# A change to a kernel

A Trainium2 kernel in Tile. Each change is traced through the code before it is run; then its result is given, and at the end why.

## The inputs

From the reference program:

~~~python
D_MODEL = 1024
BATCH = 1
SEQ = 1024
DEPTH = 2
DEC_BATCH = 8
DEC_SEQ = 4
PAST_LEN = 1024
PAGE_SIZE = 128
N_BRANCH = 4
BRANCH_W = D_MODEL // 2
POOL_WINDOWS = (2, 4, 8, 16)
POOL_GROUPS = len(POOL_WINDOWS)
POOL_GC = BRANCH_W // POOL_GROUPS
POOL_BUF = max(POOL_WINDOWS) - 1
SCONV_K = 3
CCONV_K = 31
HEAD_DK = 64
HEAD_DV = 2 * HEAD_DK
N_HEADS = BRANCH_W // HEAD_DV
ATTN_SCALE = HEAD_DK ** -0.5
ROPE_THETA = 10000.0
Q_BLOCK = 128
EPS = 1e-6
IN_SIZES = (BRANCH_W, 3 * BRANCH_W, 2 * BRANCH_W, N_HEADS * 2 * HEAD_DK, N_HEADS * 2 * HEAD_DK, N_HEADS * HEAD_DV, N_BRANCH * BRANCH_W, N_BRANCH * D_MODEL)
N_IN = sum(IN_SIZES)
kernel_name = 'hybrid_pool_conv_diffattn_step'
_drawn_inputs = setup_inputs
def setup_inputs(seed: int = 0) -> dict:
    key = jax.random.key(seed)
    ks = iter(jax.random.split(key, 32))
    def nrm(shape, sc):
        return jax.random.normal(next(ks), shape, jnp.float32) * sc
    n_pages = PAST_LEN // PAGE_SIZE
    n_used = DEC_BATCH * n_pages
    n_pool = n_used + n_used // 4
    page_table = jax.random.permutation(next(ks), n_pool)[:n_used].reshape(DEC_BATCH, n_pages).astype(jnp.int32)
    return {
        'x_prompt': nrm((BATCH, SEQ, D_MODEL), 1.0),
        'x_sample': nrm((DEC_BATCH, DEC_SEQ, D_MODEL), 1.0),
        'cache_k': nrm((DEPTH, n_pool, PAGE_SIZE, N_HEADS, 2, HEAD_DK), 1.0),
        'cache_v': nrm((DEPTH, n_pool, PAGE_SIZE, N_HEADS, HEAD_DV), 1.0),
        'page_table': page_table,
        'state_pool': nrm((DEPTH, DEC_BATCH, POOL_BUF, BRANCH_W), 1.0),
        'state_sconv': nrm((DEPTH, DEC_BATCH, SCONV_K - 1, BRANCH_W), 1.0),
        'state_cconv': nrm((DEPTH, DEC_BATCH, CCONV_K - 1, BRANCH_W), 0.5),
        'c_prompt': nrm((BATCH, D_MODEL), 1.0),
        'c_sample': nrm((DEC_BATCH, D_MODEL), 1.0),
        'w_ada': nrm((DEPTH, D_MODEL, 3 * D_MODEL), 0.5 * D_MODEL ** -0.5),
        'b_ada': nrm((DEPTH, 3 * D_MODEL), 0.01),
        'g_pre': 1.0 + nrm((DEPTH, D_MODEL), 0.05),
        'g_post': 1.0 + nrm((DEPTH, D_MODEL), 0.05),
        'w_in': nrm((DEPTH, D_MODEL, N_IN), D_MODEL ** -0.5),
        'w_pool': nrm((DEPTH, POOL_GROUPS, POOL_GC, POOL_GC), POOL_GC ** -0.5),
        'pool_scale': 1.0 + nrm((DEPTH, BRANCH_W), 0.1),
        'w_sconv': nrm((DEPTH, SCONV_K, BRANCH_W), SCONV_K ** -0.5),
        'w_cconv': nrm((DEPTH, CCONV_K, BRANCH_W), CCONV_K ** -0.5),
        'b_cconv': nrm((DEPTH, BRANCH_W), 0.01),
        'g_cnorm': 1.0 + nrm((DEPTH, BRANCH_W), 0.05),
        'b_cnorm': nrm((DEPTH, BRANCH_W), 0.01),
        'lambda_qk': nrm((DEPTH, 4, HEAD_DK), 0.1),
        'g_subln': 1.0 + nrm((DEPTH, HEAD_DV), 0.05),
        'w_branch': nrm((DEPTH, N_BRANCH, BRANCH_W, D_MODEL), BRANCH_W ** -0.5),
        'w_o': nrm((DEPTH, D_MODEL, D_MODEL), D_MODEL ** -0.5),
    }
def setup_inputs(seed=0):
    import zlib
    import numpy as np
    out = dict(_drawn_inputs(seed))
    spreads = {}
    factors = {'g_post': 2.696,
     'b_cconv': 8.0,
     'g_cnorm': 6.752,
     'b_cnorm': 59.437,
     'lambda_qk': 7.467,
     'g_subln': 6.191,
     'pool_scale': 4.757}
    for name, (base, spread) in spreads.items():
        noise = np.random.default_rng([zlib.crc32(name.encode()), seed]).standard_normal(out[name].shape)
        drawn = base * np.exp(spread * noise) if base else spread * noise
        out[name] = __import__('jax').numpy.asarray(drawn.astype(out[name].dtype))
    for name, factor in factors.items():
        out[name] = (out[name] * factor).astype(out[name].dtype)
    return out
~~~

## The kernel

This version passes the check below. Parts that the changes do not touch are left out, as marked.

~~~python
import math
from collections import deque
from contextlib import ExitStack
import concourse.bass as bass
import concourse.tile as tile
from concourse import mybir
from concourse._compat import with_exitstack
F32 = mybir.dt.float32
F32R = mybir.dt.float32r
BF16 = mybir.dt.bfloat16
I32 = mybir.dt.int32
AF = mybir.ActivationFunctionType
ALU = mybir.AluOpType
AX = mybir.AxisListType
P = 128
D = 1024
SEQ = 1024
DEPTH = 2
NB = 8
NT = 4
NS = NB * NT
T = SEQ + NS
TB = T // 3
NPR = SEQ - 2 * TB
KC = D // P
HD = 64
NH = 4
PAST = 1024
PAGE = 128
NPG = PAST // PAGE
NPOOL = NB * NPG + NB * NPG // 4
EPS = 1e-6
NEG = -1e30
NREG = 48
NORM_POOL = (2, 4)
NWA = 8
LATE = (1, 1)
HALVES = range(4), range(4, 8)
DI = (4, 2)
DY = ((14, 4), (6, 4))
GST = True
NOSYNC = mybir.DependencyInfo(mybir.DependencyClass.NoSync, mybir.DependencyReason.SCHED_ONLY)
O_A, O_B, O_C, O_HB = 0, 512, 1024, 1536
O_VAL, O_GL = 2048, 2560
O_Q, O_K, O_V = 3072, 3584, 4096
O_MG, O_MRG = 4608, 6656
BR_A, BR_B, BR_C, BR_D = 0, 1, 2, 3
MERGE_ORDER = (BR_A, BR_B, BR_D, BR_C)
def layer_units():
    at = lambda o, i: ("in", o + i * P)
# ... lines 51 to 65 left out
UNITS = layer_units()
NU = len(UNITS)
assert len(set(UNITS)) == NU == 108
VEC = {}
_o = 0
for _n, _w in (("b_ada", 24), ("g_pre", 8), ("g_post", 8), ("pool_scale", 4), ("w_sconv", 12),
               ("w_cconv", 124), ("b_cconv", 4), ("g_cnorm", 4), ("b_cnorm", 4), ("g_subln", 1)):
    VEC[_n] = (_o, _w)
    _o += _w
NVEC = _o
CST = {}
_o = 0
for _n, _w in (("ident", 128), ("maskdec", 32), ("sel", 64), ("ptab", 60), ("map", 2), ("mask", 128)):
    CST[_n] = (_o, _w)
    _o += _w
NCST = _o
@with_exitstack
def step_kernel(ctx, tc, xT, wst, wada, kc, vc, ptab, stp, sts, stc, cT, vecs, wpool, lamqk, cst, rope,
                y_o, k_o, v_o, pp_o, sp_o, cp_o, ps_o, ss_o, cs_o):
    nc = tc.nc
    ve, sc, gp, te, sp = nc.vector, nc.scalar, nc.gpsimd, nc.tensor, nc.sync
    dq = sc
    class Pool:
        def __init__(self, name, side=None, bufs=1, **kw):
            self.g = tc.tile_pool(name=name, bufs=bufs, side=side, **kw)
            self.p = self.g.__enter__()
        def __call__(self, tag, *dims, rows=P, bufs=None, dt=F32):
            return self.p.tile([rows, *dims], dt, tag=tag, name=f"{tag}_t", bufs=bufs)
        def close(self):
            self.g.__exit__(None, None, None)
    LEFT, RIGHT = "left", "right"
    def R(ap):
        return ap.bitcast(F32R)
    const = Pool("const", LEFT)
    cs = const("cs", CST["mask"][0])
    identr, maskr = const("identr", P), const("maskr", P)
    vec = const("vec", DEPTH, NVEC)
    ones = const("ones", P)
    epsc = const("epsc", 1)
    scs = const("scs", KC, 32)
    modT = [const(f"modT{l}", 24, 9) for l in range(DEPTH)]
    Am = const("Am", KC, 9)
    GG = const("GG", KC, 9)
    lamt = const("lamt", 4)
    nlam = [const(f"nlam{l}", 1) for l in range(DEPTH)]
    lamrow = [const(f"lamrow{l}", 1) for l in range(DEPTH)]
    hv = const("hv", DEPTH, 14)
    pt = const.p.tile([1, NB * NPG], I32, tag="pt", name="pt_t")
    sml = const("sml", 4, 8)
    decs = const("decs", 8)
    wp = Pool("wp", LEFT)
    dram = Pool("dram", space=bass.MemoryType.DRAM)
    xmid = dram("xmid", P, KC, TB, rows=3)
    ysp = dram("ysp", 4, P, T, rows=2 * DEPTH)
    csp = dram("csp", 4, P, T, rows=DEPTH)
    psA = Pool("psA", bufs=2, space=bass.MemoryType.PSUM)
    psm = {"M": None, "i": 0}
    def mm():
        i = psm["i"]
        psm["i"] += 1
        if psm["M"] is not None and i % 5 >= 2:
            return psm["M"]("m2", 512, bufs=3)[:, 0:TB]
        return psA("mm", 512)[:, 0:TB]
    def ms(n=512):
        return psA("ms", 512)[:, 0:n]
    def cv(name, l, i=0, n=1):
        o, _ = VEC[name]
        return vec[:, l, o + i:o + i + n]
    def cc(name, rows=P):
        o, w = CST[name]
        return cs[:rows, o:o + w]
    ident = cc("ident")
    class Ring:
        def __init__(self, pool, nst, nhl):
            self.pool, self.nst, self.nhl = pool, nst, nhl
            self.q, self.fin, self.st, self.hl = [], [], {}, {}
            self.own, self.dest, self.queue = [], {}, sp
            self.nd = self.ns = 0
        def add(self, src):
            self.q.append(src)
            self.fin.append(False)
            return len(self.q) - 1
        def load(self, t):
            self.queue.dma_start(out=t, in_=self.q[self.nd])
            self.st[self.nd] = t
            self.nd += 1
        def pump(self, upto, eng=None, load=True):
            while True:
                while load and self.nd < min(len(self.q), self.ns + self.nst):
# ... lines 155 to 175 left out
        def get(self, i):
            assert i in self.hl, (i, self.ns, self.nd)
            return self.hl[i]
        def done(self, i, eng=None, ahead=2):
            self.fin[i] = True
            del self.hl[i]
            self.pump(i + ahead, eng)
    NST, NHL = 2, 3
    rmain = Ring(wp, NST, NHL)
    last_mm = [None]
    def pace(inst, on=None):
        on = on or last_mm[0]
        if on is not None:
            tc.add_manual_dep(inst.ins, on.ins.name, NOSYNC, reason="pacing")
    def gemm(out, pairs, first=True, last=True, hook=None, on=None):
        n = len(pairs)
        for i, (lh, rh) in enumerate(pairs):
            last_mm[0] = m = te.matmul(out=out, lhsT=R(lh), rhs=R(rh), start=first and i == 0, stop=last and i == n - 1)
            if on and i == 0:
                pace(m, on)
            if hook and i % 8 == 7 and i < n - 1:
                hook()
    def three(wh, wl, xh, xl, ks, c0, n):
        c = slice(c0, c0 + n)
        return [(w[:, k], x[:, k, c]) for w, x in ((wh, xh), (wl, xh), (wh, xl)) for k in ks]
    side, fill, later, nxt = deque(), deque(), deque(), deque()
    def step_side(n=1):
        for _ in range(n):
            while side:
                try:
                    next(side[0])
                    break
                except StopIteration:
                    side.popleft()
    def skip(n):
        for _ in range(n):
            yield
    def drain_side():
        while side:
            step_side()
    def step_fill(n):
        for _ in range(n):
            if fill:
                fill.popleft()[1]()
    def drain_fill(tag=None):
        while fill and (tag is None or any(t == tag for t, _ in fill)):
            fill.popleft()[1]()
    def after_item():
        while later:
            later.popleft()()
        while nxt:
            later.append(nxt.popleft())
    def flush():
        after_item()
        after_item()
    def ada_prep(ct):
        gp.memset(scs, 0.0)
        c = scs[:, :, 0:9]
        sc.activation(out=c, in_=ct, func=AF.Tanh, scale=0.5)
        ve.scalar_tensor_tensor(out=c, in0=c, scalar=1.0, in1=ct, op0=ALU.add, op1=ALU.mult)
        ve.tensor_scalar(out=c, in0=c, scalar1=0.5, scalar2=None, op0=ALU.mult)
    def ada_mm(acc, k, w):
        c = 32 * (k % 4)
        te.matmul(out=acc[c:c + 32], lhsT=scs[:, k], rhs=w, start=k < 4, stop=k >= 4)
    def ada_unit(ring, idx, kh, acc):
        parts = ring.get(idx)
        for k in range(4):
            ada_mm(acc, 4 * kh + k, parts[k // 2][:, (k % 2) * 512:(k % 2) * 512 + 512])
        ring.done(idx, ahead=3)
    def ada_close(l, n, acc, m18):
        pb = ms().rearrange("p (a b) -> p a b", b=P)
        sc.activation(out=m18, in_=acc, func=AF.Copy)
        for j in range(4):
            tr = te.transpose(out=pb[:, j], in_=m18[:, j * P:(j + 1) * P], identity=ident)
        m = modT[l][:, 4 * n:4 * n + 4]
        b = cv("b_ada", l, 4 * n, 4).unsqueeze(2).to_broadcast([P, 4, 9])
        ve.tensor_reduce(out=m, in_=pb.rearrange("p a (c r) -> p a r c", r=32)[:, :, 0:9], axis=AX.X, op=ALU.add)
        ve.tensor_tensor(out=m, in0=m, in1=b, op=ALU.add)
        return tr
    def make_A(l, k=0, n=KC):
        g = cv("g_pre", l, k, n).unsqueeze(2).to_broadcast([P, n, 9])
        ve.scalar_tensor_tensor(out=Am[:, k:k + n], in0=modT[l][:, 8 + k:8 + k + n], scalar=1.0, in1=g, op0=ALU.add, op1=ALU.mult)
    def make_G(l):
        g = cv("g_post", l, 0, 8).unsqueeze(2).to_broadcast([P, 8, 9])
        ve.tensor_tensor(out=GG, in0=modT[l][:, 16:24], in1=g, op=ALU.mult)
    def samp(m):
        return m[:, :, 1:9].unsqueeze(2).to_broadcast([P, KC, NT, NB])
    def scols(ap):
        return ap.rearrange("p k (t b) -> p k t b", b=NB)
    def npr(b):
        return TB if b < 2 else NPR
    def two(t):
        return [t[:, 0], t[:, 1]]
    def rstd_of(x, n, scale, dg, pb=None):
        w = max(w_ for w_ in (P, TB // 4, 64) if n % w_ == 0)
        m = n // w
        pc = ms(m)[:w]
        for j in range(m):
            te.matmul(out=pc[:, j:j + 1], lhsT=x[:, j * w:(j + 1) * w], rhs=ones[:, 0:1], start=True, stop=True)
        r = const("rsm", 8, bufs=2)[:w, 0:m]
        sc.activation(out=r, in_=pc, func=AF.Sqrt, bias=epsc[:w], scale=scale)
        ve.reciprocal(out=r, in_=r)
        rs = [r] if len(dg) == 1 else [const(f"rsm{i}", 8)[:w, 0:m] for i in range(2)]
        if len(dg) == 2:
            ve.tensor_copy(out=R(rs[0]), in_=r)
            ve.tensor_tensor(out=R(rs[1]), in0=r, in1=rs[0], op=ALU.subtract)
        cast = R if len(dg) == 2 else lambda ap: ap
        for r, d in zip(rs, dg):
            d = d[:w].rearrange("p (j t) -> p j t", t=w)
            ve.tensor_tensor(out=cast(d), in0=ident[:w, :w].unsqueeze(1).to_broadcast([w, m, w]),
                             in1=r.unsqueeze(2).to_broadcast([w, m, w]), op=ALU.mult)
        pb = ms(n) if pb is None else pb
        for i, d in enumerate(dg):
            te.matmul(out=pb, lhsT=cast(ones[:w]), rhs=cast(d[:w]), start=i == 0, stop=i == len(dg) - 1)
        return pb
    def sumsq(x, t, acc):
        for i in range(2):
            k = slice(4 * i, 4 * i + 4)
            o = t[:, k] if t.shape[1] == KC else t
            sc.activation(out=o, in_=x[:, k], func=AF.Square)
            ve.tensor_reduce(out=acc[:, i], in_=o.rearrange("p k n -> p n k"), axis=AX.X, op=ALU.add)
        ve.tensor_tensor(out=acc[:, 0], in0=acc[:, 0], in1=acc[:, 1], op=ALU.add)
        return acc[:, 0]
    def norm_apply(l, b, x, t, rs, hh, hl, pool=(), ks=range(KC)):
        n = npr(b)
        if b == 2:
            ts = t[:, :, n:]
            ve.tensor_tensor(out=ts, in0=x[:, :, n:], in1=rs[:, n:].unsqueeze(1).to_broadcast([P, KC, NS]), op=ALU.mult)
            gp.tensor_tensor(out=scols(ts), in0=scols(ts), in1=samp(Am), op=ALU.mult)
            gp.tensor_tensor(out=scols(ts), in0=scols(ts), in1=samp(modT[l][:, 0:8]), op=ALU.add)
            sc.activation(out=R(hh[:, :, n:]), in_=ts, func=AF.Copy)
            gp.tensor_tensor(out=R(hl[:, :, n:]), in0=ts, in1=hh[:, :, n:], op=ALU.subtract)
        for k in ks:
            shift = modT[l][:, k, 0:1]
            tk, hk = t[:, k, :n], hh[:, k, :n]
            if k in pool:
                gp.tensor_tensor(out=tk, in0=x[:, k, :n], in1=rs[:, :n], op=ALU.mult)
                gp.tensor_scalar(out=tk, in0=tk, scalar1=Am[:, k, 0:1], scalar2=shift, op0=ALU.mult, op1=ALU.add)
                sc.activation(out=R(hk), in_=tk, func=AF.Copy)
                gp.tensor_tensor(out=R(hl[:, k, :n]), in0=tk, in1=hk, op=ALU.subtract)
            else:
                ve.scalar_tensor_tensor(out=tk, in0=x[:, k, :n], scalar=Am[:, k, 0:1], in1=rs[:, :n], op0=ALU.mult, op1=ALU.mult)
                sc.activation(out=R(hk), in_=tk, func=AF.Identity, bias=shift)
                ve.scalar_tensor_tensor(out=R(hl[:, k, :n]), in0=tk, scalar=shift, in1=hk, op0=ALU.add, op1=ALU.subtract)
    def h_tiles():
        return [hpool(f"hh{b}", KC, TB) for b in range(3)], [hpool(f"hl{b}", KC, TB) for b in range(3)]
    pages = {}
    def page(i):
        if i in pages:
            return pages[i]
        r = sp.value_load(pt[0:1, i:i + 1], min_val=0, max_val=NPOOL - 1)
        if len(pages) < NREG:
            pages[i] = r
        return r
    def setup(mk):
        sp.dma_start(out=mk, in_=cst[:, CST["mask"][0]:])
        sp.dma_start(out=vec, in_=vecs)
        sp.dma_start(out=pt, in_=ptab)
        gp.memset(ones, 1.0)
        gp.memset(epsc, EPS)
        ve.tensor_copy(out=R(identr), in_=ident)
        ve.tensor_copy(out=R(maskr), in_=mk)
    def setup_lambda(l, lq):
        lam_init = 0.8 - 0.6 * math.exp(-0.3 * l)
        sp.dma_start(out=lq, in_=lamqk[l].unsqueeze(0).to_broadcast([P, 4, HD]))
        ve.tensor_tensor(out=lq[:, 0:2], in0=lq[:, 0::2], in1=lq[:, 1::2], op=ALU.mult)
        ve.tensor_reduce(out=lamt[:, 0:2], in_=lq[:, 0:2], axis=AX.X, op=ALU.add)
        sc.activation(out=lamt[:, 2:4], in_=lamt[:, 0:2], func=AF.Exp)
        ve.tensor_tensor(out=lamt[:, 0:1], in0=lamt[:, 3:4], in1=lamt[:, 2:3], op=ALU.subtract)
        ve.tensor_scalar(out=nlam[l], in0=lamt[:, 0:1], scalar1=-lam_init, scalar2=None, op0=ALU.add)
        ve.tensor_scalar(out=lamrow[l], in0=cc("map")[:, 1:2], scalar1=nlam[l], scalar2=cc("map")[:, 0:1], op0=ALU.mult,
                         op1=ALU.add)
        for o, name, f, w in ((0, "pool_scale", 0.5, 4), (4, "g_cnorm", 0.5, 4), (8, "b_cnorm", 0.5, 4),
                              (12, "g_subln", 0.5 * (1.0 - lam_init), 1)):
            ve.tensor_scalar(out=hv[:, l, o:o + w], in0=cv(name, l, 0, w), scalar1=f, scalar2=None, op0=ALU.mult)
    ada_q, ada_tail = deque(), deque()
    def layer(l, pos, hh, hl, begun, psB):
        vdone, gdone, kqdone = [False] * NH, [False] * NH, [0] * NH
        def weights(i, n=P):
            return [w.rearrange("p (k n) -> p k n", n=n) for w in rmain.get(i)]
        def drive(units, sides=1, fills=(0,), order=None, begun={}):
            items = order or [(u, b) for u in range(len(units)) for b in range(3)]
            for n, (u, b) in enumerate(items):
                key, ev = units[u]
                i = pos[key]
                wh, wl = weights(i)
                pb, ks = (begun[u, b], HALVES[1]) if (u, b) in begun else (mm(), range(KC))
                gemm(pb, three(wh, wl, hh[b], hl[b], ks, 0, TB), first=(u, b) not in begun, hook=step_side if sides else None)
                ev(b, pb)
                after_item()
# ... lines 366 to 369 left out
                if sides:
                    step_side()
                step_fill(fills[n % len(fills)])
        qp_ = Pool(f"qp{l}", LEFT, reuse_waits="tile")
        ep = Pool(f"ep{l}", RIGHT, reuse_waits="tile")
        knew, qsv = ep("knew", NH, NS), ep("qsv", NH, NS)
        vnew, gds = ep("vnew", NH, P, rows=NS), ep("gds", NH, NS)
        wn, fin, qf = ep("wn", P), ep("fin", 64), ep("qf", 64)
        for t, n in (("rop", 4 * TB), ("tbb", T), ("vcm", T)):
            qp_(t, n)
# ... lines 380 to 386 left out
        def ev_rope(h, is_k):
            st = {}
            def ev(b, pb):
                if b == 0:
                    t = qp_("rop", 4 * TB) if is_k or h else qp_("tbb", T)
                    st["t"] = t.rearrange("p (a b) -> p a b", b=TB)
                sw, rr = st["t"][:, 2 + b % (2 if is_k or h else 1)], st["t"][:, b % 2]
# ... lines 394 to 431 left out
            def ev(b, pb):
                if b == 0:
                    st["t"] = qp_("vcm", T)
                vcm = st["t"]
                c = slice(b * TB, (b + 1) * TB)
                sc.activation(out=vcm[:, c], in_=pb, func=AF.Copy)
                gp.dma_start(out=v_o[l, h, :, c], in_=vcm[:, c])
                nxt.append(tr((0, 2, 5)[b], (2, 5, 8)[b]))
            return ev
        def ev_gate_d(h):
            def ev(b, pb):
                if b == 0:
                    gdt[h] = gq("gd", T)
                gd = gdt[h]
                th = gq("bth", TB, bufs=2)
                sc.activation(out=th, in_=pb, func=AF.Tanh, scale=0.5)
                ve.scalar_tensor_tensor(out=gd[:, b * TB:(b + 1) * TB], in0=th, scalar=1.0, in1=pb, op0=ALU.add, op1=ALU.mult)
                if b == 2:
                    sc.activation(out=gds[:, h], in_=gd[:, SEQ:], func=AF.Copy)
                    gdone[h] = True
            return ev
        def attn(h):
            E = [[ep(f"e{2 * i + j}", 1024) for j in range(2)] for i in range(2)]
            wt = [ep(f"e{4 + i}", 4, 256) for i in range(4)]
            od, msq = ep("od", 1056), ep("ms", 1024)
            def wtp(lo, k):
                return wt[2 * lo + k // 4][:, k % 4]
            def a_part(qb):
# ... lines 460 to 462 left out
                S = [psS(f"s{j}", 1024) for j in range(2)]
# ... lines 464 to 489 left out
            def t_part(qb):
                e0 = E[qb % 2][0]
                if qb % 2 == 0:
                    for lo in range(2):
                        gp.memset(wtp(lo, qb + 1)[:, 0:P], 0.0)
                c = slice((qb % 2) * P, (qb % 2) * P + P)
                for k0 in range(0, qb + 1, 4):
                    n = min(4, qb + 1 - k0)
                    pb = ms().rearrange("p (a b) -> p a b", b=P)
                    for k in range(n):
                        te.transpose(out=pb[:, k], in_=e0[:, (k0 + k) * P:(k0 + k + 1) * P], identity=ident)
                    hi, lo = wt[k0 // 4][:, :n, c], wt[2 + k0 // 4][:, :n, c]
                    sc.activation(out=R(hi), in_=pb[:, :n], func=AF.Copy)
                    ve.tensor_tensor(out=R(lo), in0=pb[:, :n], in1=hi, op=ALU.subtract)
            def pv(s):
                pb = ms(256)
                pr = []
                for k in range(2 * s + 2):
                    pr += [(vh[:, k], wtp(0, k)), (vh[:, k], wtp(1, k)), (vl[:, k], wtp(0, k))]
                gemm(pb, pr)
                sc.activation(out=od[:, s * 256:s * 256 + 256], in_=pb, func=AF.Copy)
                sc.activation(out=msq[:, s * 256:s * 256 + 256], in_=pb, func=AF.Square)
            for qb in range(10):
                if qb >= 4 and qb % 2 == 0:
                    pv(qb // 2 - 2)
                while qb >= 5 and kqdone[h] < 2 or qb >= 7 and not vdone[h]:
                    yield
                if qb >= 2:
                    t_part(qb - 2)
                    yield
                if qb < 8:
                    yield from a_part(qb)
                    yield
            yield
            pv(3)
            yield
            while not gdone[h]:
                yield
            o = od[:, :SEQ]
            for i in range(2):
                c = slice(i * 512, i * 512 + 512)
                dg = ep(f"e{i}", 1024)
                rs = rstd_of(msq[:, c], 512, 1.0 / P, two(dg.rearrange("p (i n) -> p i n", i=2)))
                ve.tensor_tensor(out=o[:, c], in0=o[:, c], in1=rs, op=ALU.mult)
                ve.scalar_tensor_tensor(out=o[:, c], in0=o[:, c], scalar=hv[:, l, 12:13], in1=gdt[h][:, c], op0=ALU.mult, op1=ALU.mult)
            gp.dma_start(out=ysp[2 * l + 1, h, :, 0:SEQ], in_=o)
        def decode(p):
            ring = [ep(f"e{i}", 1024) for i in (0, 1, 2, 3, 4, 5, 7)]
            if p == 0 and GST:
                ring.append(gq("gd", T)[:, 0:1024])
            spare = ep("od", 1056)[:, 0:1024]
            pad = ep("e6", 1024)
            S = psS("s0", 1024)
            tiles = [(kc, [(b + 4 * y, 4 * hf + j) for j in range(4)]) for hf in range(2) for b in range(4) for y in range(2)]
            tiles += [(vc, [(4 * bh + j, pg) for j in range(4)]) for pg in range(NPG) for bh in range(2)]
            bufs = {}
            def load(buf):
                i = len(bufs)
                if i < 32:
                    bufs[i] = buf
                    cache, pages_ = tiles[i]
                    for j, (b, pg) in enumerate(pages_):
                        r = page(b * NPG + pg)
                        sp.dma_start(out=buf[:, j * 256:(j + 1) * 256],
                                     in_=cache[l][bass.ds(r, 1), p].rearrange("a p n -> p (a n)"))
            def again(i):
                if not (bufs[i] is spare and len(bufs) >= 16):
                    load(bufs[i])
            def strided(t, rows, o, dims):
                f = t[rows]
                return bass.AP(tensor=f.tensor, offset=f.offset + o, ap=[f.ap[0], *dims])
            for t in ring + [spare]:
                load(t)
# ... lines 563 to 612 left out
            for g0 in (0, 4):
# ... lines 614 to 619 left out
                ve.tensor_tensor(out=wd[:, g0:g0 + 4].rearrange("p g (u q) -> p (g u) q", q=NT), in0=w[:, 0], in1=t, op=ALU.add)
            pb = ms(P)[:NS]
            te.transpose(out=pb, in_=pt_[:, 1024:1056], identity=ident)
            w = pb.rearrange("p (x a g j q) -> p j x a g q", x=2, a=2, g=4, j=2)
            t = tmpd[:NS, 0:64].rearrange("p (x a g q) -> p x a g q", x=2, a=2, g=4)
            wv = wn[:NS].rearrange("p (g l a x q) -> p l x a g q", g=4, l=2, a=2, x=2)[:, 0]
            for x in range(2):
                sc.activation(out=t[:, x], in_=w[:, 1, x], func=AF.Copy)
                ve.tensor_tensor(out=wv[:, x], in0=w[:, 0, x], in1=t[:, x], op=ALU.add)
            def pads(pg):
                w = pad[:, 256 * (pg % 4):256 * (pg % 4) + 256]
                src = wd[:, pg].rearrange("p (x b q) -> p x b q", x=2, q=NT)
                sc.activation(out=strided(w, slice(0, P), 0, [[4, 2], [32, 8], [1, 4]]), in_=src, func=AF.Copy)
                return w
            load(ep("od", 1056)[:, 0:1024])
            nw = [pads(pg) for pg in range(3)]
            yield
            yield
            O = psS("s0", 1024)[:, 0:256]
            te.matmul(out=O, lhsT=wn[:NS], rhs=vnew[:, 2 * p:2 * p + 2].rearrange("p a b -> p (a b)"), start=True, stop=False)
            for pg in range(NPG):
                w = nw[pg]
                for bh in (1, 0):
                    v = bufs[16 + 2 * pg + bh]
                    for j in range(3, -1, -1):
                        c = 32 * (4 * bh + j) - 8 * bh
                        te.matmul(out=O[32 * j:32 * j + 32], lhsT=w[:, c:c + 32], rhs=v[:, j * 256:(j + 1) * 256],
                                  start=False, stop=bh == 0 and pg == NPG - 1)
                for bh in range(2):
                    load(bufs[16 + 2 * pg + bh])
                if pg + 3 < NPG:
                    nw.append(pads(pg + 3))
                yield from skip(DY[p][1])
            sc.activation(out=osb, in_=O, func=AF.Copy)
            yield
            pb = ms(64)
            for x in range(2):
                te.matmul(out=pb[:, 32 * x:32 * x + 32], lhsT=osb[:, x * P:(x + 1) * P], rhs=cc("sel")[:, 32 * x:32 * x + 32],
                          start=x == 0, stop=x == 1, skip_group_check=True)
            sc.activation(out=fin, in_=pb, func=AF.Copy)
            sqd, rsd = wn[:, 0:64], wn[:, 64:128]
            sc.activation(out=sqd, in_=pb, func=AF.Square)
            yield
            ve.tensor_tensor(out=fin, in0=fin, in1=rstd_of(sqd, 64, 1.0 / P, [rsd]), op=ALU.mult)
            ve.scalar_tensor_tensor(out=fin, in0=fin, scalar=hv[:, l, 12:13],
                                    in1=gds[:, 2 * p:2 * p + 2].rearrange("p a b -> p (a b)"), op0=ALU.mult, op1=ALU.mult)
            for x in range(2):
                gp.dma_start(out=ysp[2 * l + 1, 2 * p + x, :, SEQ:], in_=fin[:, 32 * x:32 * x + 32])
        bt = {}
        def ub_cols(b):
            return [(slice(2 + b * TB, 2 + b * TB + npr(b)), slice(0, npr(b)))] + \
                ([(slice(1042, 1074), slice(NPR, TB))] if b == 2 else [])
        def ev_bc(c):
            def ev(b, pb):
                if b == 0:
                    bt["u"] = qp_("rop", 4 * TB)[:, :1074]
                    gp.memset(bt["u"][:, 0:2], 0.0)
                    dq.dma_start(out=bt["u"][:, 1026:1042], in_=sts[l, :, c])
                for d_, s_ in ub_cols(b):
                    sc.activation(out=bt["u"][:, d_], in_=pb[:, s_], func=AF.Copy)
            return ev
        def ev_bh(c):
            def ev(b, pb):
# ... lines 683 to 693 left out
                if b == 2:
                    jobs.append((t[:, SEQ:], 1026, 8))
                for dst, o_, s_ in jobs:
                    n = dst.shape[1]
                    ve.tensor_scalar(out=dst, in0=u[:, o_:o_ + n], scalar1=w[0], scalar2=None, op0=ALU.mult)
                    for k in (1, 2):
                        ve.scalar_tensor_tensor(out=dst, in0=u[:, o_ + k * s_:o_ + k * s_ + n], scalar=w[k], in1=dst,
                                                op0=ALU.mult, op1=ALU.add)
            return ev
        def ev_bb(c):
            def ev(b, pb):
                t = bt["t"][:, b * TB:(b + 1) * TB]
                ve.tensor_tensor(out=t, in0=t, in1=pb, op=ALU.mult)
            return ev
        def ev_gate_b(c):
            def ev(b, pb):
                th = gq("bth", TB, bufs=2)
                t = bt["t"][:, b * TB:(b + 1) * TB]
                sc.activation(out=th, in_=pb, func=AF.Tanh, scale=0.5)
                ve.scalar_tensor_tensor(out=th, in0=th, scalar=1.0, in1=pb, op0=ALU.add, op1=ALU.mult)
                ve.scalar_tensor_tensor(out=t, in0=th, scalar=0.5, in1=t, op0=ALU.mult, op1=ALU.mult)
                if b == 2:
                    gp.dma_start(out=ysp[2 * l, c], in_=bt["t"])
            return ev
        def win(o, i, ev):
            return (("in", o + i * P), ev)
# ... lines 720 to 756 left out
        qp_.close()
        cpool = Pool(f"cp{l}", LEFT, bufs=2, reuse_waits="tile")
        gpool = Pool(f"gp{l}", LEFT, reuse_waits="tile")
        sg = gpool("sg", T)
        u_a, ga = gpool("ua", 1191), [gpool(f"ga{i}", T) for i in range(2)]
        s_a = [gpool("sa", 1191), gpool("sb", 1191)]
        def ev_gl(c):
            def ev(b, pb):
                s = sg[:, b * TB:(b + 1) * TB]
                sc.activation(out=s, in_=pb, func=AF.Tanh, scale=0.5)
                gp.tensor_scalar(out=s, in0=s, scalar1=0.5, scalar2=0.5, op0=ALU.mult, op1=ALU.add)
            return ev
# ... lines 769 to 789 left out
            def samples():
                a = st["a"] = cpool("acc", T)
                us = u[:, 1054:1326]
                for i in (0, 16):
                    prd = gpool("prd", 16, 31)
                    v = bass.AP(tensor=us.tensor, offset=us.offset + i, ap=[us.ap[0], [1, 16], [8, 31]])
                    wb = cv("w_cconv", l, c * 31, 31).unsqueeze(1).to_broadcast([P, 16, 31])
                    ve.tensor_tensor(out=prd, in0=v, in1=wb, op=ALU.mult)
                    ve.tensor_reduce(out=a[:, SEQ + i:SEQ + i + 16], in_=prd, axis=AX.X, op=ALU.add)
                ve.tensor_scalar(out=a[:, SEQ:], in0=a[:, SEQ:], scalar1=cv("b_cconv", l, c), scalar2=None, op0=ALU.add)
            def tap(k):
                def f():
                    a, v = st["a"][:, 0:SEQ], u[:, k:k + SEQ]
                    if k == 0:
                        ve.tensor_scalar(out=a, in0=v, scalar1=w(0), scalar2=cv("b_cconv", l, c), op0=ALU.mult, op1=ALU.add)
                    else:
                        pace(ve.scalar_tensor_tensor(out=a, in0=v, scalar=w(k), in1=a, op0=ALU.mult, op1=ALU.add))
                    if k == 30:
                        gp.dma_start(out=csp[l, c], in_=st["a"])
                return f
# ... lines 810 to 812 left out
        FR = (2,)
# ... lines 814 to 824 left out
        sc.activation(out=R(wph), in_=wps4, func=AF.Copy)
        ve.tensor_tensor(out=R(wpl), in0=wps4, in1=wph, op=ALU.subtract)
        dh, dl = mx("dh", T), mx("dl", T)
        adone = [False] * 4
        def ev_gate_a(c):
            def ev(b, pb):
                g = ga[c % 2][:, b * TB:(b + 1) * TB]
                sc.activation(out=g, in_=pb, func=AF.Tanh, scale=0.5)
                ve.scalar_tensor_tensor(out=g, in0=g, scalar=1.0, in1=pb, op0=ALU.add, op1=ALU.mult)
            return ev
# ... lines 835 to 880 left out
        psM = psm["M"] = Pool(f"psM{l}", space=bass.MemoryType.PSUM)
# ... lines 882 to 894 left out
        m18 = mp("m18", 512)
        lnp = None
        def ada_side():
            while ada_tail:
                ada_tail.popleft()()
            if ada_q:
                idx, l_, n, kh = ada_q.popleft()
                if kh == 0:
                    ada_side.acc = psM("ada", 512)
                acc = ada_side.acc
                ada_unit(rmain, idx, kh, acc)
                if kh == 1:
                    ada_tail.append(lambda: ada_close(l_, n, acc, m18))
        def ev_mrg(th):
            def ev(b, pb):
                sc.activation(out=th[:, b * TB:(b + 1) * TB], in_=pb, func=AF.Tanh, scale=0.5)
            return ev
        def reload(c, which):
            r = lnp("rld", T, bufs=2)
            dq.dma_start(out=r, in_=ysp[2 * l + which, c])
            sc.activation(out=R(yh[:, c]), in_=r, func=AF.Copy)
            ve.tensor_tensor(out=R(yl[:, c]), in0=r, in1=yh[:, c], op=ALU.subtract)
        def layernorm():
            for b in range(3):
                cl = slice(b * TB, (b + 1) * TB)
                x, t = lnp("lx", 4, TB), lnp("lt", 4, TB)
                s1, s2 = lnp("ls1", TB), lnp("ls2", TB)
                dq.dma_start(out=x, in_=csp[l, :, :, cl].rearrange("c p n -> p c n"))
                yield from skip(6)
                ve.tensor_reduce(out=s1, in_=x.rearrange("p k n -> p n k"), axis=AX.X, op=ALU.add)
                yield from skip(3)
                pb = ms(TB)
                te.matmul(out=pb, lhsT=ones, rhs=s1, start=True, stop=True)
                ve.scalar_tensor_tensor(out=x, in0=pb.unsqueeze(1).to_broadcast([P, 4, TB]), scalar=-1.0 / 512, in1=x,
                                        op0=ALU.mult, op1=ALU.add)
                sc.activation(out=t, in_=x, func=AF.Square)
                ve.tensor_reduce(out=s2, in_=t.rearrange("p k n -> p n k"), axis=AX.X, op=ALU.add)
                yield from skip(6)
                rs = rstd_of(s2, TB, 1.0 / 512, [lnp("ls1", TB), lnp("ls3", TB)])
                ve.tensor_tensor(out=x, in0=x, in1=rs.unsqueeze(1).to_broadcast([P, 4, TB]), op=ALU.mult)
                for c in range(4):
                    sc.activation(out=t[:, c], in_=x[:, c], func=AF.Tanh, bias=hv[:, l, 8 + c:9 + c], scale=hv[:, l, 4 + c:5 + c])
                    ve.tensor_scalar(out=x[:, c], in0=x[:, c], scalar1=cv("g_cnorm", l, c), scalar2=cv("b_cnorm", l, c),
                                     op0=ALU.mult, op1=ALU.add)
                ve.scalar_tensor_tensor(out=x, in0=t, scalar=1.0, in1=x, op0=ALU.add, op1=ALU.mult)
                gp.dma_start(out=csp[l, :, :, cl].rearrange("c p n -> p c n"), in_=x)
                yield from skip(3)
        def ev_gate_c(c):
            st = {}
            def ev(b, pb):
                if b == 0:
                    st["x"] = lnp("rld", T, bufs=2)
                    dq.dma_start(out=st["x"], in_=csp[l, c])
                cl = slice(b * TB, (b + 1) * TB)
                th = lnp("ls1", TB) if b % 2 else lnp("ls2", TB)
                x = st["x"][:, cl]
                sc.activation(out=th, in_=pb, func=AF.Tanh, scale=0.5)
                ve.scalar_tensor_tensor(out=th, in0=th, scalar=1.0, in1=pb, op0=ALU.add, op1=ALU.mult)
                ve.scalar_tensor_tensor(out=x, in0=th, scalar=0.25, in1=x, op0=ALU.mult, op1=ALU.mult)
                sc.activation(out=R(yh[:, c, cl]), in_=x, func=AF.Copy)
                ve.tensor_tensor(out=R(yl[:, c, cl]), in0=x, in1=yh[:, c, cl], op=ALU.subtract)
            return ev
        split = []
        def split_merged(d):
            if not split:
                split.extend(h_tiles())
            for b in range(3):
                mh, ml = split[0][b][:, d], split[1][b][:, d]
                m = mg[:, d, b * TB:(b + 1) * TB]
                sc.activation(out=R(mh), in_=m, func=AF.Copy, scale=0.5)
                ve.scalar_tensor_tensor(out=R(ml), in0=m, scalar=0.5, in1=mh, op0=ALU.mult, op1=ALU.subtract)
        for mi, n in enumerate(MERGE_ORDER):
            if n == BR_C:
                drain_side()
# ... lines 969 to 997 left out
            if mi == 0:
                drain_fill()
                cpool.close()
                lnp = Pool(f"lnp{l}", LEFT, reuse_waits="tile")
            if mi < 2:
                for c in range(4):
# ... lines 1004 to 1007 left out
        flush()
        lnp.close()
        mp.close()
        yp.close()
# ... lines 1012 to 1023 left out
        for b in range(3):
            n = npr(b)
            ob, xb = op("ob", KC, TB, bufs=2), op("xb", KC, TB)
            gp.dma_start(out=xb, in_=(xT if l == 0 else xmid)[b])
            ssq = op("ssq", TB)
            for d in range(KC):
                wh, wl = weights(wo[d])
                pb = mm()
                gemm(pb, three(wh, wl, mh[b], ml[b], range(KC), 0, TB))
                sc.activation(out=ob[:, d, :n], in_=pb[:, :n], func=AF.Copy, scale=GG[:, d, 0:1])
                if b == 2:
                    sc.activation(out=ob[:, d, n:], in_=pb[:, n:], func=AF.Copy)
                s_ = ssq if d == 0 else op("sq", TB, bufs=2)
                sc.activation(out=s_, in_=pb, func=AF.Square)
                if d:
                    (gp if d < KC - 1 else ve).tensor_tensor(out=ssq, in0=ssq, in1=s_, op=ALU.add)
                if b == 2:
                    rmain.done(wo[d])
            if b == 2:
                ve.tensor_tensor(out=scols(ob[:, :, n:]), in0=scols(ob[:, :, n:]), in1=samp(GG), op=ALU.mult)
            rs = rstd_of(ssq, TB, 1.0 / D, two(op("acc", 2, TB)), psM("ada", 512)[:, 0:TB])
            for d in range(0, KC, 2):
                o_, x_ = ob[:, d:d + 2], xb[:, d:d + 2]
                ve.tensor_tensor(out=o_, in0=o_, in1=rs.unsqueeze(1).to_broadcast([P, 2, TB]), op=ALU.mult)
                (gp if d % 4 else ve).tensor_tensor(out=x_, in0=x_, in1=o_, op=ALU.add)
            if not last:
                gp.dma_start(out=xmid[b], in_=xb)
                rs = rstd_of(sumsq(xb, ob, op("acc", 2, TB)), TB, 1.0 / D, two(op("acc", 2, TB)))
                for t, x in zip(nh, "hl"):
                    t.append(hpool(f"h{x}{b}", KC, TB))
                norm_apply(l + 1, b, xb, ob, rs, nh[0][b], nh[1][b])
            else:
                for d in range(0, KC, 4):
                    sp.dma_start(out=y_o[b][:, d:d + 4], in_=xb[:, d:d + 4])
        wop.close()
        op.close()
        psM.close()
        psm["M"] = None
        return nh
    with tc.manual_schedule(engines={mybir.EngineType.SP}):
        hpool = Pool("h", LEFT, reuse_waits="tile")
        h = h_tiles()
        sx = Pool("sx", RIGHT, reuse_waits="tile")
        xb0, accs = [sx(f"x{b}", KC, TB) for b in range(3)], [sx(f"acc{b}", 2, TB) for b in range(3)]
        tx = sx("tx", 4, TB)
        su = Pool("su", RIGHT, reuse_waits="tile")
        wa, m18 = {}, su("m18", 512)
        ct = su("ct", KC, 9)
        sp.dma_start(out=ct, in_=cT)
        def ada_load(n):
            for kq in range(4):
                wa[n, kq] = su("wa", 2, 512, bufs=NWA)
                sp.dma_start(out=wa[n, kq], in_=wada[0, n, kq])
        def ada_first(n, acc):
            for k in range(KC):
                ada_mm(acc, k, wa[n, k // 2][:, k % 2])
            return ada_close(0, n, acc, m18)
        def rstd_x(b):
            a = accs[b]
            pb = rstd_of(a[:, 0], TB, 1.0 / D, [a[:, 1]])
            sc.activation(out=a[:, 0], in_=pb, func=AF.Copy)
        for b in range(2):
            sp.dma_start(out=xb0[b], in_=xT[b])
        sp.dma_start(out=cs, in_=cst[:, :CST["mask"][0]])
        ada_load(0)
        setup(su("mk", P))
        ada_load(2)
        ada_prep(ct)
        pos = []
        adas = [(0, n, kh) for n in (4, 5) for kh in range(2)] + [(1, n, kh) for n in range(6) for kh in range(2)]
        for l in range(DEPTH):
            po = {}
            for i_, u in enumerate(UNITS[:NU - KC]):
                po[u] = rmain.add(wst[l, i_])
                if l == 0 and u[0] == "in" and u[1] >= O_MRG and u[1] // P % 2:
# ... lines 1099 to 1103 left out
        for b in range(2):
            sumsq(xb0[b], tx, accs[b])
        ada_first(0, psA("mm", 512))
        rstd_x(0)
# ... lines 1108 to 1115 left out
        ada_load(3)
        psB, begun = Pool("psB", bufs=4, space=bass.MemoryType.PSUM), {}
        sb = [p_(t, 512)[:, 0:TB] for p_, t, n in ((psB, "b", 4), (psA, "mm", 2)) for _ in range(n)]
        for n in (1, 3):
            tr = ada_first(n, ms())
        make_A(0, 4, 4)
        for b in range(2):
            if b:
                sumsq(xb0[2], tx, accs[2])
                rstd_x(2)
            norm_apply(0, b, xb0[b], xb0[b], accs[b][:, 0], h[0][b], h[1][b], NORM_POOL, HALVES[0])
# ... lines 1127 to 1142 left out
_OUT_SHAPES = [
# ... lines 1144 to 1147 left out
def _consts():
    import numpy as np
    c = np.zeros((P, NCST), np.float32)
    def put(name, a):
        o, w = CST[name]
        c[:a.shape[0], o:o + w] = a
# ... lines 1154 to 1160 left out
    ob, ox = r // 32 + 4 * (r % 16 // 8), r % 8 // 4
# ... lines 1162 to 1166 left out
    put("ptab", np.tile(np.array(pt, np.float32).reshape(1, 60), (P, 1)))
# ... lines 1168 to 1172 left out
    rope = np.stack([np.tile(cos, (4, 1)), np.concatenate([-sin, sin, -sin, sin], 0)])
# ... lines 1174 to 1216 left out
    yt = o[0].transpose(0, 3, 2, 1).reshape(T, D)
# ... lines 1218 to 1228 left out
_INS = ["xT", "wst", "wada", "kc", "vc", "ptab", "stp", "sts", "stc", "cT", "vecs", "wpool", "lamqk", "cst", "rope"]
def kernel(**inputs):
# ... lines 1231 to 1238 left out
    for name in _INS:
        a = _np.ascontiguousarray(laid[name])
        arrays[f"in_{name}_dram"] = a
        args.append(nc.dram_tensor(f"in_{name}_dram", a.shape, _mybir.dt.from_np(a.dtype), kind="ExternalInput").ap())
    for i, shape in enumerate(_OUT_SHAPES):
        args.append(nc.dram_tensor(f"out_{i}_dram", shape, F32, kind="ExternalOutput").ap())
# ... lines 1245 to 1249 left out
~~~

## The check

Each version is built for the chip and then run in the instruction-level simulator with its race detector on. The run must end, and the outputs must be finite and agree with the reference within bounds. A version can fail by a data race, a semaphore race, a deadlock, NaN or inf, wrong values, a read of memory that it has not written, or a refusal by the build. The simulator fills memory that was never written with NaN and refuses most reads of bytes that still belong to an earlier tile. Tile gives a tile its slot at its first write; tiles of one tag take their slots in the order in which the code first writes them, while other ready work may be reordered; a deadlock over slots is found when the kernel is built.

## Change 1, to the kernel above

~~~diff
--- before.py
+++ after.py
@@ -254,7 +254,9 @@
         return tr
     def make_A(l, k=0, n=KC):
         g = cv("g_pre", l, k, n).unsqueeze(2).to_broadcast([P, n, 9])
-        ve.scalar_tensor_tensor(out=Am[:, k:k + n], in0=modT[l][:, 8 + k:8 + k + n], scalar=1.0, in1=g, op0=ALU.add, op1=ALU.mult)
+        a = Am[:, k:k + n]
+        ve.scalar_tensor_tensor(out=a, in0=modT[l][:, 8 + k:8 + k + n], scalar=1.0, in1=g, op0=ALU.add, op1=ALU.mult)
+        ve.tensor_scalar(out=a, in0=a, scalar1=-0.5, scalar2=None, op0=ALU.mult)
     def make_G(l):
         g = cv("g_post", l, 0, 8).unsqueeze(2).to_broadcast([P, 8, 9])
         ve.tensor_tensor(out=GG, in0=modT[l][:, 16:24], in1=g, op=ALU.mult)
@@ -266,27 +268,23 @@
         return TB if b < 2 else NPR
     def two(t):
         return [t[:, 0], t[:, 1]]
-    def rstd_of(x, n, scale, dg, pb=None):
-        w = max(w_ for w_ in (P, TB // 4, 64) if n % w_ == 0)
-        m = n // w
-        pc = ms(m)[:w]
-        for j in range(m):
-            te.matmul(out=pc[:, j:j + 1], lhsT=x[:, j * w:(j + 1) * w], rhs=ones[:, 0:1], start=True, stop=True)
-        r = const("rsm", 8, bufs=2)[:w, 0:m]
-        sc.activation(out=r, in_=pc, func=AF.Sqrt, bias=epsc[:w], scale=scale)
-        ve.reciprocal(out=r, in_=r)
-        rs = [r] if len(dg) == 1 else [const(f"rsm{i}", 8)[:w, 0:m] for i in range(2)]
-        if len(dg) == 2:
-            ve.tensor_copy(out=R(rs[0]), in_=r)
-            ve.tensor_tensor(out=R(rs[1]), in0=r, in1=rs[0], op=ALU.subtract)
-        cast = R if len(dg) == 2 else lambda ap: ap
-        for r, d in zip(rs, dg):
-            d = d[:w].rearrange("p (j t) -> p j t", t=w)
-            ve.tensor_tensor(out=cast(d), in0=ident[:w, :w].unsqueeze(1).to_broadcast([w, m, w]),
-                             in1=r.unsqueeze(2).to_broadcast([w, m, w]), op=ALU.mult)
+    def rstd_of(x, scale, parts, yt, pb=None):
+        n = x.shape[-1]
+        y, t = yt
         pb = ms(n) if pb is None else pb
-        for i, d in enumerate(dg):
-            te.matmul(out=pb, lhsT=cast(ones[:w]), rhs=cast(d[:w]), start=i == 0, stop=i == len(dg) - 1)
+        if parts:
+            hi, lo = parts
+            sc.activation(out=R(hi), in_=x, func=AF.Copy, scale=scale)
+            ve.scalar_tensor_tensor(out=R(lo), in0=x, scalar=scale, in1=hi, op0=ALU.mult, op1=ALU.subtract)
+            for i in range(2):
+                te.matmul(out=pb, lhsT=R(ones), rhs=R(parts[i]), start=i == 0, stop=i == 1)
+        else:
+            te.matmul(out=pb, lhsT=ones, rhs=x, start=True, stop=True)
+            ve.tensor_scalar(out=pb, in0=pb, scalar1=scale, scalar2=None, op0=ALU.mult)
+        sc.activation(out=y, in_=pb, func=AF.Abs_reciprocal_sqrt, bias=epsc)
+        sc.activation(out=t, in_=y, func=AF.Square)
+        ve.scalar_tensor_tensor(out=pb, in0=pb, scalar=EPS, in1=t, op0=ALU.add, op1=ALU.mult)
+        ve.scalar_tensor_tensor(out=pb, in0=pb, scalar=-3.0, in1=y, op0=ALU.add, op1=ALU.mult)
         return pb
     def sumsq(x, t, acc):
         for i in range(2):
@@ -346,7 +344,7 @@
         ve.tensor_scalar(out=lamrow[l], in0=cc("map")[:, 1:2], scalar1=nlam[l], scalar2=cc("map")[:, 0:1], op0=ALU.mult,
                          op1=ALU.add)
         for o, name, f, w in ((0, "pool_scale", 0.5, 4), (4, "g_cnorm", 0.5, 4), (8, "b_cnorm", 0.5, 4),
-                              (12, "g_subln", 0.5 * (1.0 - lam_init), 1)):
+                              (12, "g_subln", -0.25 * (1.0 - lam_init), 1)):
             ve.tensor_scalar(out=hv[:, l, o:o + w], in0=cv(name, l, 0, w), scalar1=f, scalar2=None, op0=ALU.mult)
     ada_q, ada_tail = deque(), deque()
     def layer(l, pos, hh, hl, begun, psB):
@@ -528,8 +526,8 @@
             o = od[:, :SEQ]
             for i in range(2):
                 c = slice(i * 512, i * 512 + 512)
-                dg = ep(f"e{i}", 1024)
-                rs = rstd_of(msq[:, c], 512, 1.0 / P, two(dg.rearrange("p (i n) -> p i n", i=2)))
+                dg, yt = [ep(f"e{i + x}", 1024).rearrange("p (i n) -> p i n", i=2) for x in (0, 2)]
+                rs = rstd_of(msq[:, c], 1.0 / P, two(dg), two(yt))
                 ve.tensor_tensor(out=o[:, c], in0=o[:, c], in1=rs, op=ALU.mult)
                 ve.scalar_tensor_tensor(out=o[:, c], in0=o[:, c], scalar=hv[:, l, 12:13], in1=gdt[h][:, c], op0=ALU.mult, op1=ALU.mult)
             gp.dma_start(out=ysp[2 * l + 1, h, :, 0:SEQ], in_=o)
@@ -657,10 +655,10 @@
                 te.matmul(out=pb[:, 32 * x:32 * x + 32], lhsT=osb[:, x * P:(x + 1) * P], rhs=cc("sel")[:, 32 * x:32 * x + 32],
                           start=x == 0, stop=x == 1, skip_group_check=True)
             sc.activation(out=fin, in_=pb, func=AF.Copy)
-            sqd, rsd = wn[:, 0:64], wn[:, 64:128]
+            sqd, yd = wn[:, 0:64], wn[:, 64:128]
             sc.activation(out=sqd, in_=pb, func=AF.Square)
             yield
-            ve.tensor_tensor(out=fin, in0=fin, in1=rstd_of(sqd, 64, 1.0 / P, [rsd]), op=ALU.mult)
+            ve.tensor_tensor(out=fin, in0=fin, in1=rstd_of(sqd, 1.0 / P, None, (yd, qf)), op=ALU.mult)
             ve.scalar_tensor_tensor(out=fin, in0=fin, scalar=hv[:, l, 12:13],
                                     in1=gds[:, 2 * p:2 * p + 2].rearrange("p a b -> p (a b)"), op0=ALU.mult, op1=ALU.mult)
             for x in range(2):
@@ -930,8 +928,9 @@
                 sc.activation(out=t, in_=x, func=AF.Square)
                 ve.tensor_reduce(out=s2, in_=t.rearrange("p k n -> p n k"), axis=AX.X, op=ALU.add)
                 yield from skip(6)
-                rs = rstd_of(s2, TB, 1.0 / 512, [lnp("ls1", TB), lnp("ls3", TB)])
-                ve.tensor_tensor(out=x, in0=x, in1=rs.unsqueeze(1).to_broadcast([P, 4, TB]), op=ALU.mult)
+                rs = rstd_of(s2, 1.0 / 512, [lnp(f"lr{i}", TB) for i in range(2)], [t[:, i] for i in range(2)])
+                ve.scalar_tensor_tensor(out=x, in0=rs.unsqueeze(1).to_broadcast([P, 4, TB]), scalar=-0.5, in1=x,
+                                        op0=ALU.mult, op1=ALU.mult)
                 for c in range(4):
                     sc.activation(out=t[:, c], in_=x[:, c], func=AF.Tanh, bias=hv[:, l, 8 + c:9 + c], scale=hv[:, l, 4 + c:5 + c])
                     ve.tensor_scalar(out=x[:, c], in0=x[:, c], scalar1=cv("g_cnorm", l, c), scalar2=cv("b_cnorm", l, c),
@@ -1041,14 +1040,15 @@
                     rmain.done(wo[d])
             if b == 2:
                 ve.tensor_tensor(out=scols(ob[:, :, n:]), in0=scols(ob[:, :, n:]), in1=samp(GG), op=ALU.mult)
-            rs = rstd_of(ssq, TB, 1.0 / D, two(op("acc", 2, TB)), psM("ada", 512)[:, 0:TB])
+            rs = rstd_of(ssq, 1.0 / D, two(op("parts", 2, TB)), two(op("yt", 2, TB)), psM("ada", 512)[:, 0:TB])
             for d in range(0, KC, 2):
                 o_, x_ = ob[:, d:d + 2], xb[:, d:d + 2]
-                ve.tensor_tensor(out=o_, in0=o_, in1=rs.unsqueeze(1).to_broadcast([P, 2, TB]), op=ALU.mult)
+                ve.scalar_tensor_tensor(out=o_, in0=rs.unsqueeze(1).to_broadcast([P, 2, TB]), scalar=-0.5, in1=o_,
+                                        op0=ALU.mult, op1=ALU.mult)
                 (gp if d % 4 else ve).tensor_tensor(out=x_, in0=x_, in1=o_, op=ALU.add)
             if not last:
                 gp.dma_start(out=xmid[b], in_=xb)
-                rs = rstd_of(sumsq(xb, ob, op("acc", 2, TB)), TB, 1.0 / D, two(op("acc", 2, TB)))
+                rs = rstd_of(sumsq(xb, ob, op("acc", 2, TB)), 1.0 / D, two(op("parts", 2, TB)), two(op("yt", 2, TB)))
                 for t, x in zip(nh, "hl"):
                     t.append(hpool(f"h{x}{b}", KC, TB))
                 norm_apply(l + 1, b, xb, ob, rs, nh[0][b], nh[1][b])
@@ -1080,7 +1080,7 @@
             return ada_close(0, n, acc, m18)
         def rstd_x(b):
             a = accs[b]
-            pb = rstd_of(a[:, 0], TB, 1.0 / D, [a[:, 1]])
+            pb = rstd_of(a[:, 0], 1.0 / D, None, (a[:, 1], tx[:, 0]))
             sc.activation(out=a[:, 0], in_=pb, func=AF.Copy)
         for b in range(2):
             sp.dma_start(out=xb0[b], in_=xT[b])
~~~

### Trace

1. The diff, hunk by hunk.
 - `make_A`: a second VectorE op multiplies `Am[:, k:k+n]` by -0.5 in place.
 - `rstd_of`: the column-sum, Sqrt, reciprocal and diagonal route is replaced. A ones-matmul goes into `pb`, then Abs_reciprocal_sqrt into `y`, Square into `t`, and two VectorE ops in place on `pb`. Tags `rsm`, `rsm0`, `rsm1` and tile `pc` vanish.
 - `setup_lambda`: the `hv` column 12 factor goes from 0.5 to -0.25.
 - `attn`: `dg` on `e0`/`e1`, new `yt` on `e2`/`e3`.
 - `decode`: `yd` is `wn[:, 64:128]`, and `t` is `qf`.
 - `layernorm`: new tags `lr0`, `lr1`; `ls3` goes; `y`, `t` are `t[:, 0]`, `t[:, 1]`; the product takes -0.5.
 - Output phase: new tags `parts`, `yt` in `op`; the product takes -0.5.
 - `rstd_x`: `y` is `a[:, 1]`, `t` is `tx[:, 0]`.

2. What value does `rstd_of` return? Let v be the mean square. After the matmul `pb` = v. `y` is about (v+eps)^-0.5 and `t` = y². Then `pb` = (v+EPS)·t, about 1, and then `pb` = (pb-3)·y, about -2y. One Newton step for the reciprocal root is y(3-(v+eps)y²)/2, which is exactly -0.5 times this. Every consumer therefore needs one factor of -0.5 and no more.

3. Is that factor present once everywhere?
 - `norm_apply`, non-pool: `x * Am * rs`, with `Am` carrying -0.5; the shift is added afterwards, unscaled. Pool branch: `x * rs`, then `Am`, then shift. Samples: `rs`, then `samp(Am)`, then the shift. All give one factor.
 - `attn` and `decode`: both multiply by `hv[:, l, 12:13]`, and -0.25 = 0.5 · -0.5.
 - `layernorm` and the output phase: `scalar=-0.5` in the product itself. Their other factors are `g_cnorm`, `hv` 4 and 8, and `GG`, none of which changed.
 No consumer is doubled and none is missed among the printed ones. `make_A` recomputes from `modT` each call, so a later call cannot compound the -0.5.

4. Does `scale` act once? With `parts`, `hi` = round(x·scale) and `lo` = x·scale - hi, so the two matmuls sum to v. Without them, the matmul sums raw x and `tensor_scalar` multiplies `pb` by `scale`. Once on either path. `rstd_x` passes 1/1024, decode 1/128, layernorm 1/512; these match the former scales.

5. Matmul shapes and groups. `ones` is [128,128] and `n` is 352, 512 or 64, so each output fits one bank (352·4 = 1408 B, 512·4 = 2048 B). The pair runs with `start=i == 0, stop=i == 1`; the first clears the written bits and the second adds. Both operands of the float32r form have matching type: `R(parts[i])` is written through `R(hi)` and `R(lo)`, and the old code already fed `R(ones)` filled by the same memset. The plain form uses float32 on both sides, as `lhsT=ones, rhs=s1` does.

6. Operand legality. `(pb+EPS)*t` has one PSUM tensor and one SBUF tensor; the same holds for `(pb-3)*y`. The Trainium skill's PSUM page warns that a second PSUM input on VectorE reads as zeros. `t` and `y` are SBUF at every call, so this does not arise. PSUM output is fp32, the width required. In layernorm and the output phase, `in0` is the broadcast PSUM `rs`, and `in1` is SBUF `x` or `o_`. GpSimd must not see `rs` in PSUM: with `pool=NORM_POOL`, `rs` is `accs[b][:, 0]` in SBUF, and the layer-1 call leaves `pool=()`. Closed.

7. Could ScalarE and VectorE meet on the bank of `pb`? ScalarE reads `pb` for `y`. VectorE then needs `t`, which needs `y`, so the data chain itself orders the Newton ops. The `tensor_scalar` before it is a write that `y` reads, which Tile's tracking turns into a wait. The waits that went with `pc` guarded only `pc`.

8. Are in-place rewrites safe with respect to `x`? In `rstd_x`, x is `a[:, 0]`, `y` is `a[:, 1]`, whose last reader was the add in `sumsq`; the matmul consumes `a[:, 0]` before the final copy writes it. `tx[:, 0]` was scratch of `sumsq`, and the next `sumsq` rewrites it first. For b=2 the order is `sumsq(xb0[2], tx, ...)` then `rstd_x(2)`, the same pattern.

9. Attention tags. For i=0, `dg` is `e0` and `yt` is `e2`; for i=1, `e1` and `e3`. Who still needs old `e2`? `E[1][0]` is last read by `t_part(7)` at qb=9, and `E[1][1]` belongs to `a_part`, whose last trip is qb=7; its body is partly left out, but no call follows. `wt` sits on `e4` to `e7`, untouched, and `pv(3)` reads those. Halves are 512 wide from 1024. The next user of `e2` is a later `attn` or `decode`; side work runs one generator at a time through `side[0]`, so first writes keep code order and the SP loads wait only on earlier work. No cycle shows.

10. Decode. `sqd` is `wn[:, 0:64]` and `yd` is `wn[:, 64:128]`, with `wn`'s matmul reads finished before. `qf` is 64 wide, as `n` = 64. Does p=1 need what p=0 left in `qf`? `qsv` holds all four heads (128 columns), while `qf` has 64; the filling lines are left out, so a refill per `p` is not proven. Within one `decode`, the scores are complete well before `fin`.

11. Layernorm. `t` was read by the reduction into `s2`, then `t[:, 0]` and `t[:, 1]` take `y` and Square. The product uses `pb`, not `t`, and Tanh rewrites `t[:, c]` afterwards. `lr0` and `lr1` are written before the matmuls read them. `ls1` now keeps only `s1` here; `ev_gate_c` takes `ls1` after `drain_side()`. Order holds.

12. Output phase. Is `acc` from `sumsq` preserved? x is `acc[:, 0]`, while `parts` and `yt` are other tags; each tag's second tile of a trip is first written after the first one's last reader. `ssq` is only read. `psM("ada", 512)` serves as before.

13. Space. `op` grows by 2 · 2816 = 5632 B, `lnp` by 1408 B, `const` shrinks by 128 B. Partial output-phase sum: `h` 67584, `op` 46464, const near 8400, plus `wp` and the pool `wop`, whose sizes are left out. The merge phase likewise has unprinted tiles beside `h`, `mg`, `yh`, `yl`. No total can be formed, and this remains an open risk.

14. Numbers. Abs_reciprocal_sqrt is table-driven, and the Trainium skill's ScalarE page warns only of Rsqrt's accuracy; it does not treat this function. The Newton step squares a seed error: 1e-3 becomes about 1.5e-6. The argument is at least 1e-6, so `y` is at most about 1000 and stays finite.

15. Weighing. Algebra, signs, operand placement and lifetimes all hold in the printed lines. The riskiest new access is `yt` on `e2`/`e3` in `attn`; it is closed by `if qb >= 2: t_part(qb - 2)`, whose last trip ends before `pv(3)`. Residual doubts are the space in `op` and `lnp`, and the refill of `qf`. A pass is the forecast.

Verdict before the run: it passes the check (chance of passing: 79 in 100).

### Result

The version passed the check. It also gave the right result on a Trainium2 chip.

## Why change 1 passed

A near version deadlocked:

~~~text
DeadlockException: Deadlock detected!
Tile xb_t_13722 (needed by I-13723, InstDMACopy from kernel.py::1016) is waiting for a slot of tag 'xb' of pool 'op0' (bufs=1); all of that tag's slots are held by xb_t_13433.
Tile acc_t_13688 (needed by I-13690, InstActivation from kernel.py::272) is waiting for a slot of tag 'acc' of pool 'op0' (bufs=1); all of that tag's slots are held by acc_t_13682.
Tile ob_t_14010 (needed by I-14039, InstActivation from kernel.py::1022) is waiting for a slot of tag 'ob' of pool 'op0' (bufs=2); all of that tag's slots are held by ob_t_13432, ob_t_13721.
[cut]
~~~

From that version to this one (the hunks that bear on the fault; 8 others are left out):

~~~diff
--- before.py
+++ after.py
@@ -266,16 +269,21 @@
     def two(t):
         return [t[:, 0], t[:, 1]]
-    def rstd_of(x, n, scale, dg, pb=None):
+    def rstd_of(x, scale, parts, yt, pb=None):
+        n = x.shape[-1]
+        y, t = yt
         pb = ms(n) if pb is None else pb
-        if dg:
-            hi, lo = dg
+        if parts:
+            hi, lo = parts
             sc.activation(out=R(hi), in_=x, func=AF.Copy, scale=scale)
             ve.scalar_tensor_tensor(out=R(lo), in0=x, scalar=scale, in1=hi, op0=ALU.mult, op1=ALU.subtract)
             for i in range(2):
-                te.matmul(out=pb, lhsT=R(ones), rhs=R(dg[i]), start=i == 0, stop=i == 1)
+                te.matmul(out=pb, lhsT=R(ones), rhs=R(parts[i]), start=i == 0, stop=i == 1)
         else:
             te.matmul(out=pb, lhsT=ones, rhs=x, start=True, stop=True)
             ve.tensor_scalar(out=pb, in0=pb, scalar1=scale, scalar2=None, op0=ALU.mult)
-        ve.tensor_scalar(out=pb, in0=pb, scalar1=EPS, scalar2=-0.5, op0=ALU.add, op1=ALU.pow)
+        sc.activation(out=y, in_=pb, func=AF.Abs_reciprocal_sqrt, bias=epsc)
+        sc.activation(out=t, in_=y, func=AF.Square)
+        ve.scalar_tensor_tensor(out=pb, in0=pb, scalar=EPS, in1=t, op0=ALU.add, op1=ALU.mult)
+        ve.scalar_tensor_tensor(out=pb, in0=pb, scalar=-3.0, in1=y, op0=ALU.add, op1=ALU.mult)
         return pb
     def sumsq(x, t, acc):
@@ -1031,12 +1041,13 @@
             if b == 2:
                 ve.tensor_tensor(out=scols(ob[:, :, n:]), in0=scols(ob[:, :, n:]), in1=samp(GG), op=ALU.mult)
-            rs = rstd_of(ssq, TB, 1.0 / D, two(op("acc", 2, TB)), psM("ada", 512)[:, 0:TB])
+            rs = rstd_of(ssq, 1.0 / D, two(op("parts", 2, TB)), two(op("yt", 2, TB)), psM("ada", 512)[:, 0:TB])
             for d in range(0, KC, 2):
                 o_, x_ = ob[:, d:d + 2], xb[:, d:d + 2]
-                ve.tensor_tensor(out=o_, in0=o_, in1=rs.unsqueeze(1).to_broadcast([P, 2, TB]), op=ALU.mult)
+                ve.scalar_tensor_tensor(out=o_, in0=rs.unsqueeze(1).to_broadcast([P, 2, TB]), scalar=-0.5, in1=o_,
+                                        op0=ALU.mult, op1=ALU.mult)
                 (gp if d % 4 else ve).tensor_tensor(out=x_, in0=x_, in1=o_, op=ALU.add)
             if not last:
                 gp.dma_start(out=xmid[b], in_=xb)
-                rs = rstd_of(sumsq(xb, ob, op("acc", 2, TB)), TB, 1.0 / D, two(op("acc", 2, TB)))
+                rs = rstd_of(sumsq(xb, ob, op("acc", 2, TB)), 1.0 / D, two(op("parts", 2, TB)), two(op("yt", 2, TB)))
                 for t, x in zip(nh, "hl"):
                     t.append(hpool(f"h{x}{b}", KC, TB))
~~~

The likeliest place to break is the second `rstd_of` call in the output phase, inside `if not last:`. Its `x` is the slot returned by `sumsq(xb, ob, op("acc", 2, TB))`.

The near version also took its halves from `two(op("acc", 2, TB))`, and tag `acc` has bufs=1. There the first write of the new tile is `sc.activation(out=R(hi), in_=x, func=AF.Copy, scale=scale)`, which itself reads the old tile. The old tile cannot be released before that read, and the read cannot issue before the release. The message names this pair: `acc_t_13688`, needed by I-13690, an InstActivation, waits for `acc_t_13682`. The `xb` and `ob` waits are likely its consequences, since `norm_apply` never finishes with them.

This version uses `two(op("parts", 2, TB))`, so the writer and its source hold different tags. `yt` is separate too; its next tile can wait for the earlier Newton reads without blocking itself.

The kernel before the change also asked for `acc` twice. It was protected because the matmuls into `pc` read `x` first, and `dg` was written only afterwards from `r`. The rule comes from the code and the message: a one-slot tag cannot supply a new tile as the output of an instruction that reads the slot's current tile.

The trace in hindsight. Step 12 decided it: `acc` against "other tags", with each second tile written after the first one's last reader. It does not spell out that the first write of `hi` reads `acc`, which rules out the same one-slot tag for both.

Step 14 is false in "warns only of Rsqrt's accuracy": the ScalarE page names `Rsqrt` and `Reciprocal`. Its 1e-3 seed error is an assumption.

Recounted, step 13 holds: `op` grows 2 · 2816 = 5632 B, `lnp` 1408 B, and the partial `op` sum is 46464 B. The built version settles its space doubt. The passing runs settle the `qf` doubt of step 10, which rested on left-out lines, as did part of step 9 on `a_part`.

To carry over. When a helper's first write to a scratch tile now reads its input directly, check at every call that the input is not the current tile of the same one-slot tag; the removed intermediate step may have been what released it.
